# A change to a kernel

A Trainium2 kernel in Tile. Each change is traced through the code before it is run; then its result is given, and at the end why.

## The inputs

From the reference program:

~~~python
D_MODEL = 1024
BATCH = 1
SEQ = 512
DEPTH = 1
DEC_BATCH = 8
DEC_SEQ = 8
PAST_LEN = 4096
PAGE_SIZE = 128
SSM_INNER = D_MODEL
SSM_HEAD_DIM = 64
SSM_HEADS = SSM_INNER // SSM_HEAD_DIM
SSM_GROUPS = 2
SSM_STATE = 128
SSM_CONV = 4
SSM_CHUNK = 64
SSM_CONV_DIM = SSM_INNER + 2 * SSM_GROUPS * SSM_STATE
ML_HEADS = 4
ML_V_DIM = D_MODEL // ML_HEADS
ML_QK_DIM = ML_V_DIM // 2
ML_INNER = ML_HEADS * ML_V_DIM
ML_QK_WIDTH = ML_HEADS * ML_QK_DIM
ML_CHUNK = 64
MIX_WIDTH = SSM_INNER + ML_INNER
IN_WIDTH = SSM_INNER + SSM_CONV_DIM + SSM_HEADS + 2 * ML_QK_WIDTH + ML_INNER + 2 * ML_HEADS + ML_INNER
N_MEM = 256
X_HEADS = 4
X_HEAD_DIM = D_MODEL // X_HEADS
X_WIDTH = X_HEADS * X_HEAD_DIM
FFN_HIDDEN = ((8 * D_MODEL + 3 * 256 - 1) // (3 * 256)) * 256
EPS = 1e-6
kernel_name = 'hymba_ssd_mlstm_memxattn_step'
~~~

The reference program's inputs, by name, type and shape:

~~~text
x_prompt: float32 [1, 512, 1024]
x_sample: float32 [8, 8, 1024]
mem_prompt: float32 [1, 256, 1024]
state_ssm: float32 [1, 8, 16, 64, 128]
state_conv: float32 [1, 8, 3, 1536]
state_mlstm_c: float32 [1, 8, 4, 128, 256]
state_mlstm_n: float32 [1, 8, 4, 128]
state_mlstm_m: float32 [1, 8, 4]
cache_mem_k: float32 [1, 8, 256, 4, 256]
cache_mem_v: float32 [1, 8, 256, 4, 256]
g_pre_mix: float32 [1, 1024]
w_in: float32 [1, 1024, 5656]
conv_w: float32 [1, 4, 1536]
conv_b: float32 [1, 1536]
dt_bias: float32 [1, 16]
a_log: float32 [1, 16]
d_skip: float32 [1, 16]
g_ssm_out: float32 [1, 1024]
b_igate: float32 [1, 4]
b_fgate: float32 [1, 4]
g_mlstm_out: float32 [1, 1024]
w_out: float32 [1, 2048, 1024]
g_post_mix: float32 [1, 1024]
g_mem: float32 [1, 1024]
w_mem_k: float32 [1, 1024, 1024]
w_mem_v: float32 [1, 1024, 1024]
g_pre_x: float32 [1, 1024]
w_xq: float32 [1, 1024, 1024]
w_xo: float32 [1, 1024, 1024]
g_post_x: float32 [1, 1024]
g_pre_ffn: float32 [1, 1024]
w_gate: float32 [1, 1024, 2816]
w_up: float32 [1, 1024, 2816]
w_down: float32 [1, 2816, 1024]
g_post_ffn: float32 [1, 1024]
~~~

## The kernel

This version passes the check below. Parts that the changes do not touch are left out, as marked.

~~~python
from contextlib import ExitStack
import ml_dtypes
import numpy as np
import concourse.bacc as bacc
import concourse.bass as bass
import concourse.tile as tile
from concourse import mybir
from concourse.bass_utils import run_bass_kernel_spmd
F32 = mybir.dt.float32
F32R = mybir.dt.float32r
BF16 = mybir.dt.bfloat16
AF = mybir.ActivationFunctionType
ALU = mybir.AluOpType
AX = mybir.AxisListType
PSUM = bass.MemoryType.PSUM
P = 128
T = 576
# ... lines 18 to 20 left out
KT = 8
# ... lines 22 to 94 left out
def build(nc, tc, ctx, I, O):
    V, A, G, S, TE = nc.vector, nc.scalar, nc.gpsimd, nc.sync, nc.tensor
    mm = TE.matmul
    cp = ctx.enter_context(tc.tile_pool(name="const", bufs=1))
    wp = ctx.enter_context(tc.tile_pool(name="weights", bufs=1))
    big = ctx.enter_context(tc.tile_pool(name="big", bufs=1))
# ... lines 101 to 106 left out
    def SL(slot, name, dt=F32, shape=(P, KT, T)):
        return big.tile(list(shape), dt, name=name, tag="s%d" % slot, bufs=1)
# ... lines 109 to 134 left out
            raw = wp.tile([P, 1024], F32, name="raw", tag="raw", bufs=2)
# ... lines 136 to 139 left out
        hi, lo = [(pool or wp).tile([P, 1024], F32R, name=k, tag=k, bufs=NWX if pool else 3) for k in ("whi", "wlo")]
# ... lines 141 to 148 left out
    def split(hi, lo, src, eng=None):
        A.copy(hi, src)
        (eng or V).tensor_tensor(lo, src, hi.bitcast(F32), op=ALU.subtract)
# ... lines 152 to 169 left out
    pows, ssq_mm, rops, rows = [], [], [], []
    def rstd_cols(ssq, chunks, name, d=1024.0, alloc=None):
# ... lines 172 to 186 left out
        V.tensor_tensor(a, y, y, op=ALU.mult)
        V.scalar_tensor_tensor(a, a, -0.5, v, op0=ALU.mult, op1=ALU.mult)
        rops.append(V.scalar_tensor_tensor(r, a, 1.5, y, op0=ALU.add, op1=ALU.mult))
# ... lines 190 to 202 left out
        s = pool.tile([P, w], F32, name=name, tag="ssq", bufs=2)
        return s
    def add_sq(pool, ssq, src, j, w=T, eng=None, t0=0, q=None):
# ... lines 206 to 209 left out
                q = pool.tile([P, T if w > 320 else 320], F32, name="sq", tag="sq", bufs=2)
# ... lines 211 to 218 left out
    ml = stv.enter_context(tc.tile_pool(name="ml", bufs=1, reuse_waits="tile"))
# ... lines 220 to 241 left out
    wi = [[wp.tile([P, 1024], F32R, name=k, tag=k, bufs=3) for k in ("whi", "wlo")] for _ in range(2)]
    raws = [wp.tile([P, 1024], F32, name="raw", tag="raw", bufs=2) for _ in range(2)]
# ... lines 244 to 269 left out
    st = ExitStack()
    sp = st.enter_context(tc.tile_pool(name="startp", bufs=1, reuse_waits="tile"))
    ssqx = sp.tile([P, 640], F32, name="ssqx")
    G.memset(ssqx[:, T:640], 1.0)
    with tc.high_priority(offset=300), tc.issue_after(uhk.ins), tc.issue_after(ulk.ins):
# ... lines 275 to 279 left out
    with tc.issue_after(stop.ins), tc.high_priority(offset=300):
# ... lines 281 to 287 left out
    with tc.issue_after(last[0].ins), tc.issue_after(last[1].ins):
        w3 = split_w(I["win"][4], cut=1024)
    ps0.append([BP("ps_in")[:, :256], None])
    stop = gemm(ps0[3][0], [(*w3, KT)], U, UL, 0, 256)
    with tc.issue_after(stop.ins), tc.high_priority(offset=300):
        rstd_rows(rx, CHUNKS, rxb)
    st.close()
    def in_tile(i, evac, cut=CUT):
        if i < 5:
            for (t0, n), ps in zip(HALVES, ps0[i - 1]):
                if ps is None:
# ... lines 299 to 302 left out
        else:
            with tc.issue_after(pows[0].ins), tc.issue_after(rops[0].ins):
                w = split_w(I["win"][i], cut=cut, acc=True)
# ... lines 306 to 310 left out
    bcp = stb.enter_context(tc.tile_pool(name="bcp", bufs=1, reuse_waits="tile"))
# ... lines 312 to 314 left out
    gp_ = stgp.enter_context(tc.tile_pool(name="gates", bufs=1, reuse_waits="tile"))
# ... lines 316 to 321 left out
    def gate_tile():
        with tc.issue_after(rops[0].ins):
            hi, lo = split_w(I["win"][0], cut=1024)
        h3, l3 = [w.rearrange("p (k c) -> p k c", c=P) for w in (hi, lo)]
        V.tensor_copy(h3[:, :, 64:104], l3[:, :, 0:40])
        for t0, n in HALVES:
            ps = GP("ps_in")[:, :n]
            for k in range(KT):
                mm(ps[0:104, :], h3[:, k, 0:104], U(k, t0, n), start=k == 0, stop=k == KT - 1, skip_group_check=True)
                mm(ps[0:40, :], h3[:, k, 0:40], UL(k, t0, n), start=False, stop=k == KT - 1, skip_group_check=True)
# ... lines 332 to 335 left out
            A.activation(xc, xc, AF.Identity, bias=gb[0:40, :], scale=C32("sgn")[0:40, :])
    st = ExitStack()
    cv = st.enter_context(tc.tile_pool(name="conv", bufs=1, reuse_waits="tile"))
    convo = cv.tile([P, 12, 27], F32, name="convo")
    cst = cv.tile([P, 12, NB, 3], F32, name="cst")
    S.dma_start(cst, I["convst"])
    def conv_tile(j, dst):
# ... lines 343 to 356 left out
        A.activation(ac[:, 0:600], cb[:, 0:600], AF.Identity, scale=PAR("convw", 4 * j), bias=PAR("convb", j))
# ... lines 358 to 363 left out
    qk = SL(1, "qk")
# ... lines 365 to 375 left out
    st.close()
# ... lines 377 to 379 left out
    S.dma_start(rmask, I["rmask"])
# ... lines 381 to 385 left out
    A.activation(e1, e1, AF.Exp, scale=-1.0)
    pl = row("pl", 36)
    V.tensor_scalar(pl, e1, L1P[9], None, op0=ALU.mult)
    for k in range(8, -1, -1):
        V.scalar_tensor_tensor(pl, pl, L1P[k], e1, op0=ALU.add, op1=ALU.mult)
    V.scalar_tensor_tensor(pl, x36, 0.0, pl, op0=ALU.max, op1=ALU.add)
# ... lines 392 to 394 left out
    V.tensor_tensor_scan(cum, rmask, la, 0.0, op0=ALU.mult, op1=ALU.add)
    r4 = slice(32, 36)
    r1 = row("r1", 100)
    with tc.issue_after(pows[0].ins):
        G.memset(r1, 0.0)
    A.copy(r1[0:16, :], cum[0:16, :])
    A.copy(r1[32:48, :], pl[0:16, :])
    i2, mrw, mp = row("i2"), row("mrw", tag="xg"), row("mp", tag="pl")
    l2, gpr = row("l2", tag="e1"), row("gpr", tag="rmask")
    G.tensor_copy(l2[r4, :], la[r4, :])
    G.memset(l2[r4, TP:T:8], NEG)
# ... lines 406 to 409 left out
    V.tensor_tensor_scan(mrw[r4, :], l2[r4, :], i2[r4, :], 0.0, op0=ALU.add, op1=ALU.max)
# ... lines 411 to 415 left out
    V.tensor_tensor(sx[r4, :], cum[r4, :], mrw[r4, :], op=ALU.subtract)
    V.tensor_tensor(sx[r4, :], sx[r4, :], mp[r4, :], op=ALU.add)
    V.tensor_tensor(gpr[r4, :], ig[r4, :], cum[r4, :], op=ALU.subtract)
    V.tensor_tensor(gpr[r4, :], gpr[r4, :], mp[r4, :], op=ALU.subtract)
    r2 = row("r2", 4, tag="i2")
    A.copy(r1[64:68, :], gpr[r4, :])
    A.copy(r1[96:100, :], sx[r4, :])
    A.copy(r2, mrw[r4, :])
    V.tensor_copy(cdup, cum[0:16, TP:T].unsqueeze(1).to_broadcast([16, 2, TS]))
    A.copy(mrow, r2[:, TP:T])
    btt, d1t = row("btt", 48, BF16, tag="ig"), row("d1t", 48, tag="e1")
    for st_, src, n in ((cumst, cum[0:16, :], 16), (sxst, sx[r4, :], 4)):
# ... lines 428 to 432 left out
        V.tensor_tensor(d1, src, bt, op=ALU.subtract)
        V.tensor_copy(bt, d1)
        A.copy(st_[32:32 + n, :], bt)
        V.tensor_tensor(d1, d1, bt, op=ALU.subtract)
        A.copy(st_[64:64 + n, :], d1)
    with tc.high_priority(offset=1000):
        psc = MP("ps_ct")
        for c in range(4):
            TE.transpose(psc[:, c * 104:c * 104 + 100], r1[:, c * P:(c + 1) * P], ident[0:100, 0:100])
            TE.transpose(psc[:, c * 104 + 100:c * 104 + 104], r2[:, c * P:(c + 1) * P], ident[0:4, 0:4])
        A.copy(CT[:, 0:4, :], psc[:, 0:416].rearrange("p (c k) -> p c k", c=4))
        psc = MP("ps_ct2")
        TE.transpose(psc[:TS, 0:100], r1[:, TP:T], ident[0:100, 0:100])
        TE.transpose(psc[:TS, 100:104], r2[:, TP:T], ident[0:4, 0:4])
# ... lines 447 to 450 left out
        V.tensor_tensor(wend[:, 0:4, :], en[:, :, 0:16], CT[:, 0:4, 0:16], op=ALU.subtract)
# ... lines 452 to 456 left out
        V.tensor_tensor(wend[:TS, 4, :], pse[:TS, 0:16], CT[:TS, 4, 0:16], op=ALU.subtract)
# ... lines 458 to 462 left out
        A.activation(expnm, CT[:, 0:4, 100:104], AF.Exp, scale=-1.0)
        V.tensor_scalar(ncum, CT[:, 0:4, 0:16], -1.0, None, op0=ALU.mult)
    S.dma_start(O["mo"][:, 0:1], r2[:, 511:512])
    S.dma_start(O["mo"][:, 1:9], r2[:, 519:576:8])
    stgp.close()
    y = xs
    st = ExitStack()
    sd = st.enter_context(tc.tile_pool(name="ssd", bufs=1, reuse_waits="tile"))
    maskp4 = C16("maskp").unsqueeze(1).to_broadcast([P, 4, P])
    def ssd_prompt(g):
# ... lines 473 to 485 left out
        for c in range(4):
# ... lines 487 to 492 left out
            xdt.append(xd)
# ... lines 494 to 504 left out
            hs.append(h)
        S.dma_start(O["ssmp"][:, g * 512:(g + 1) * 512], hs[4].rearrange("p h k -> p (h k)"))
        for j in range(4):
# ... lines 508 to 510 left out
            for k in range(2):
# ... lines 512 to 520 left out
                lms.append(lm)
# ... lines 522 to 540 left out
    def stacks(pool, a, b, hb, nb=1):
# ... lines 542 to 547 left out
        V.tensor_tensor(sa_[l, :], a[r, :], sa_[r, :].bitcast(F32), op=ALU.subtract)
        A.copy(sb_[r, :], b[r, :])
        V.tensor_tensor(sb_[o, :], b[r, :], sb_[r, :].bitcast(F32), op=ALU.subtract)
# ... lines 551 to 553 left out
    sd = st2.enter_context(tc.tile_pool(name="ssds", bufs=1, side="right", reuse_waits="tile"))
# ... lines 555 to 579 left out
    for g in range(2):
# ... lines 581 to 587 left out
        V.tensor_tensor(lm, pb3[:TS], CT[:TS, 4, 8 * g:8 * g + 8].unsqueeze(2).to_broadcast([TS, 8, TS]), op=ALU.subtract)
        G.tensor_tensor(lm, lm, masks8, op=ALU.add)
# ... lines 590 to 607 left out
    for b in range(4):
        hns = [sd.tile([P, 16, 64], F32, name="h0", tag="t4", bufs=3) for _ in range(2)]
        for hb in range(2):
            S.dma_start(hns[hb], I["h0"][4 * hb + b])
# ... lines 612 to 617 left out
        for hb in range(2):
            bb, hn, (bst, xst) = 4 * hb + b, hns[hb], hbs[hb]
            bm = sd.tile([96, 256], F32R, name="bm", tag="bm", bufs=1)
            A.activation(bm, bst.bitcast(F32), AF.Copy, scale=C32("bmask")[:96, b:b + 1])
# ... lines 622 to 637 left out
    st.close()
    stb.close()
    zp = stv.enter_context(tc.tile_pool(name="zp", bufs=1, reuse_waits="tile"))
    for j in range(1, 8):
        qk_tile(j)
    vt4 = SL(2, "vt4", F32, (P, 4, 4, 258))
# ... lines 644 to 669 left out
    def v_evac(h):
        def ev(c, ps):
            if c < 4:
                for i in range(2):
                    A.activation(vt4[:, c + i, h, 0:256], ps[:, 256 * i:256 * i + 256], AF.Copy, scale=rx[:, c + i:c + i + 1])
            else:
                A.copy(vts[:TS, h, 0:256], ps[TS:P, 0:256])
                V.tensor_tensor(vts[:TS, h, 0:256], vts[:TS, h, 0:256], ps[:TS, 0:256], op=ALU.add)
                A.activation(vts[:TS, h, 0:256], vts[:TS, h, 0:256], AF.Copy, scale=rx[:TS, 4:5])
        return ev
    for h in range(4):
        gemm_tok(I["wv"][h], U, UL, CHUNKS, v_evac(h), True)
    st = ExitStack()
    mp_ = st.enter_context(tc.tile_pool(name="mlp", bufs=1, reuse_waits="tile"))
# ... lines 684 to 691 left out
        V.tensor_tensor(d, d, ex, op=ALU.max)
# ... lines 693 to 696 left out
        V.tensor_tensor(v, d, d, op=ALU.mult)
        V.tensor_tensor(v, v, ss, op=ALU.mult)
        V.tensor_scalar(v, v, 1.0 / 256.0, EPS, op0=ALU.mult, op1=ALU.add)
        G.tensor_tensor(yy, v, C32("nhalf")[:, :n4], op=ALU.pow)
        V.tensor_tensor(a, yy, yy, op=ALU.mult)
        V.scalar_tensor_tensor(a, a, -0.5, v, op0=ALU.mult, op1=ALU.mult)
        V.scalar_tensor_tensor(a, a, 1.5, yy, op0=ALU.add, op1=ALU.mult)
        V.tensor_tensor(a, a, d, op=ALU.mult)
# ... lines 705 to 721 left out
        V.tensor_tensor(dm, dm, pss, op=ALU.mult)
# ... lines 723 to 754 left out
    ms = st2.enter_context(tc.tile_pool(name="mls", bufs=1, side="right", reuse_waits="tile"))
# ... lines 756 to 765 left out
    G.tensor_tensor(ds_, ds_, masks4, op=ALU.add)
# ... lines 767 to 782 left out
    for hb in range(2):
# ... lines 784 to 789 left out
        for b in range(4):
            bb = 4 * hb + b
            c0 = ms.tile([P, 4, 258], F32, name="c0", tag="t4", bufs=3)
            S.dma_start(c0, I["c0"][bb])
# ... lines 794 to 797 left out
            A.activation(km, kst.bitcast(F32), AF.Copy, scale=C32("bmask")[:96, b:b + 1])
# ... lines 799 to 813 left out
        A.activation(ex, psx[:, 0:1], AF.Exp, scale=-1.0)
# ... lines 815 to 822 left out
    st.close()
    def tmp():
        return ml.tile([P, 512], F32, name="tmp", tag="tmp", bufs=2)
    def z_evac(j):
        def ev(t0, n, ps):
            t = tmp()[:, 0:n]
            V.tensor_tensor(ps, ps, rxb[:, t0:t0 + n], op=ALU.mult)
            A.activation(t, ps, AF.Tanh, scale=0.5)
            V.scalar_tensor_tensor(t, t, 1.0, ps, op0=ALU.add, op1=ALU.mult)
            yj = y[:, j, t0:t0 + n]
            V.scalar_tensor_tensor(yj, t, 0.5, yj, op0=ALU.mult, op1=ALU.mult)
            add_sq(None, ssqg[j // 4], yj, j % 4, n, t0=t0, q=t)
        return ev
    ssqg = [zp.tile([P, 640], F32, name="ssqg%d" % g) for g in range(2)]
    for g in range(2):
        G.memset(ssqg[g][:, T:640], 1.0)
    for j in range(8):
        in_tile(21 + j, z_evac(j))
    big0 = ctx.enter_context(tc.tile_pool(name="big0", bufs=1, side="right", reuse_waits="tile"))
    def SL0(name, dt=F32R):
        return big0.tile([P, KT, T], dt, name=name, tag="s0", bufs=1)
# ... lines 844 to 849 stand in the diff
        gn_rc[g] = ssqg[g], rstd_cols([ssqg[g]], CHUNKS, "rg%d" % g, 512.0, GP)
    def gn_apply(g):
        rb, rc = gn_rc[g]
        rb = rb[:, 0:T]
# ... lines 854 to 867 stand in the diff
    mixm_l = SL(4, "mixm_l", F32R)
    ogs = ml.tile([P, KT, TS], F32, name="ogs")
    def og_evac(j):
        def ev(t0, n, ps):
            t = tmp()[:, 0:n]
            V.tensor_tensor(t, ps, rxb[:, t0:t0 + n], op=ALU.mult)
            A.activation(t, t, AF.Tanh, scale=0.5)
            hm = qk[:, 4 * (j % 2) + j // 2, t0:t0 + 256]
            V.scalar_tensor_tensor(hm, t[:, 0:256], 1.0, hm, op0=ALU.add, op1=ALU.mult)
            if t0:
                G.tensor_copy(ogs[:, j, :], t[:, 256:320])
        return ev
# ... lines 880 to 889 left out
    ph = ctx.enter_context(tc.tile_pool(name="rows", bufs=1, reuse_waits="tile"))
    spb.close()
    pn.append(ctx.enter_context(tc.tile_pool(name="pn", bufs=1, space=PSUM, reuse_waits="tile")))
    def ssq_tile(name):
        ssq = ph.tile([P, 640], F32, name=name, tag="ssq", bufs=2)
# ... lines 895 to 905 left out
    def pre_parts(i, x, h_, l_, gain, js=range(8)):
        t0, n = HALVES[i]
        c = slice(t0, t0 + n)
        for j in js:
            A.activation(h_[:, j, c], x[:, j, c], AF.Copy, scale=PAR(gain, j))
            V.scalar_tensor_tensor(l_[:, j, c], x[:, j, c], PAR(gain, j), h_[:, j, c].bitcast(F32),
                                   op0=ALU.mult, op1=ALU.subtract)
    def pre_sums(i, x, ssq, js=range(8)):
        t0, n = HALVES[i]
        for j in js:
            add_sq(ph, ssq, x[:, j, t0:t0 + n], j, n, t0=t0)
# ... lines 917 to 919 left out
        rstd_rows(rc, HCHUNKS[i], rb, B1)
        return rc
    def rb_tile(name):
        return ph.tile([P, T], F32, name=name, tag="rb", bufs=2)
    recent = {}
    def weights(key, src, n=1024, pool=None, cut=CUT, acc=False):
        for kept in recent.values():
            for k, w in kept:
                if k == key:
                    return w
        kept = recent.setdefault(pool, [])
        kept.append((key, split_w(src, n, cut, acc, pool)))
        if len(kept) > (NWX if pool else 3):
            kept.pop(0)
        return kept[-1][1]
    f = SL(5, "f_mix")
    st = ExitStack()
    at = st.enter_context(tc.tile_pool(name="attn", bufs=1, reuse_waits="tile"))
    PRE = [("xo", 0), ("xo", 1), ("g", 0), ("u", 0), ("g", 1), ("u", 1), ("g", 2), ("u", 2), ("g", 4), ("g", 5), ("u", 4),
           ("u", 5)]
    pre = dr.tile([P, len(PRE), 1024], F32, name="pre")
    evs, ahead = [], []
    def presplit(n):
        while ahead:
            n_, c, t_ = ahead.pop(0)
            h_ = at.tile([P, 1024], F32R, name="preh", tag="prh", bufs=1)
            with tc.issue_after(evs[-1].ins):
                A.copy(h_[:, c], t_[:, c])
            V.tensor_tensor(t_[:, c], t_[:, c], h_[:, c].bitcast(F32), op=ALU.subtract)
            G.dma_start(pre[:, n_, c], t_[:, c])
        for _ in range(n):
            n_ = turns.pop(0)
            k, j = PRE[n_]
            c = slice(512 if j == 5 else 0, 1024)
            t_ = at.tile([P, 1024], F32, name="prel", tag=("pr", "prl", "mv")[n_ % 3], bufs=1)
# ... lines 955 to 961 stand in the diff
        def __init__(s, j):
            s.j = j
            s.r1 = wp.tile([P, 1024], F32, name="raw", tag="raw", bufs=2)
# ... lines 965 to 985 stand in the diff
            fh, fl = ((s.h1, s.l1), (s.h2, s.l2), (s.h3, s.l3), (s.h4, s.l4))[w // 2]
            c0 = 4 * (w % 2)
            for k in range(4):
                c = slice((c0 + k) * P, (c0 + k + 1) * P)
                mm(ps, fh[:, c], b[0][:, k, :], start=start and k == 0, stop=False, skip_group_check=True)
                mm(ps, fh[:, c], b[1][:, k, :], start=False, stop=False, skip_group_check=True)
                m = mm(ps, fl[:, c], b[0][:, k, :], start=False, stop=k == 3, skip_group_check=True)
            return m
        def out(s, a, i):
            return f[:, s.j + a, EH[i]]
        def keep(s, a, i, ps):
# ... lines 997 to 1021 stand in the diff
            hm, g_ = qk[:, 4 * (j % 2) + j // 2, EH[i]], ghalf[:, j:j + 1]
# ... lines 1023 to 1054 stand in the diff
            V.scalar_tensor_tensor(memh[:, 1, k, :], memraw[:, k, :], PAR("g_mem", k), memh[:, 0, k, :].bitcast(F32),
                                   op0=ALU.mult, op1=ALU.subtract)
            add_sq(ph, ssqm, memraw[:, k, :], k, 256)
    rmem = {}
    def memory_norm():
        rmem[0] = rstd_cols([ssqm], CHUNKS[:2], "rmem", alloc=B1)
        rstd_rows(rmem[0], CHUNKS[:2], rmem_b, B1)
    def o2_evac(j):
        def ev(t0, n, ps):
            fj = f[:, j, t0:t0 + n]
            V.tensor_tensor(fj, fj, ps, op=ALU.add)
            add_sq(ph, ssq, fj, j, n, t0=t0)
            evs.append(A.activation(fj, fj, AF.Copy, scale=PAR("g_pmix", j)))
        return ev
    def out2(j, i):
        return gemm2([(*weights(("o", j), I["wout"][j, 1], cut=1024), KT)], act(mixm_h), act(mixm_l), o2_evac(j), "ps_o2", [i])
    rb, rb2 = rb_tile("po_rb"), rb_tile("p2_rb")
    ssq2 = ssq_tile("ssq2")
    def wm_split(i):
        split_w(I["wmk"][6 + i] if i < 2 else I["wmv"][3][:, i - 2, :], to=wm[i])
    def chain2(i, js):
# ... lines 1076 to 1086 stand in the diff
            S.dma_start(memraw[:, k:k + 2, :], I["memT"][:, k:k + 2, :])
    out2(0, 1)
    out2(1, 1)
    presplit(2)
    wmh, wml = SL0("wmh").rearrange("p k t -> p (k t)"), SL(2, "wml", F32R).rearrange("p k t -> p (k t)")
    wm = [(wmh[:, 1024 * i:1024 * i + 1024], wml[:, 1024 * i:1024 * i + 1024]) for i in range(4)]
    wm_split(0)
    wm_split(1)
    for j in range(2, 4):
        out2(j, 1)
        out2(j, 0)
        presplit(2 * (j < 3))
        memory(range(4 * j - 8, 4 * j - 4))
        wm_split(j)
    memory_norm()
    x = SL(1, "x1")
    S.dma_start(x[:, 0:4, :], I["xT"][:, 0:4, :])
    S.dma_start(x[:, 4:8, :], I["xT"][:, 4:8, :])
    for j in range(4, 8):
        out2(j, 1)
    m = out2(7, 0)
    with tc.issue_after(m.ins):
        rc = rstd_cols([ssq], HCHUNKS[1], "po1", alloc=B0)
    m = out2(6, 0)
    with tc.issue_after(m.ins):
        rstd_rows(rc, HCHUNKS[1], rb, B0)
    u2h = SL(3, "u2h", F32R)
    u2l = SL(4, "u2l", F32R)
    chain2(1, range(0, 4))
    out2(5, 0)
# ... lines 1117 to 1123 stand in the diff
    def mem_key(h, ws=None):
        mk = aq.tile([P, 2, 2, 256], F32R, name="mk", tag="mk", bufs=1)
        mo = aq.tile([P, 2, 256], F32, name="mko", tag="mo", bufs=2)
        for kk in range(2):
            ps = GP("ps_mk")[:, 0:256]
            m = gemm(ps, [(*(ws[kk] if ws else split_w(I["wmk"][2 * h + kk])), KT)], mem_act(0), mem_act(1), 0, 256)
            V.tensor_tensor(mo[:, kk, :], ps, rmem_b, op=ALU.mult)
            split(mk[:, 0, kk, :], mk[:, 1, kk, :], mo[:, kk, :], None if ws else G)
        S.dma_start(O["mk"][:, 2 * h:2 * h + 2, :], mo)
        return (mk, m) if ws else mk
    def mem_value(h, ws=None):
        mv = at.tile([P, 2, 2, 256], F32R, name="mv", tag="mv", bufs=1)
        mo = aq.tile([P, 2, 256], F32, name="mvo", tag="mo", bufs=2)
        def ev(_, ps):
            for c in range(2):
                A.activation(mo[:, c, :], ps[:, c * 256:(c + 1) * 256], AF.Copy, scale=rmem[0][:, c:c + 1])
            split(mv[:, 0], mv[:, 1], mo)
            S.dma_start(O["mv"][:, :, h * 256:(h + 1) * 256], mo)
        m = gemm_tok(I["wmv"][h], mem_act(0), mem_act(1), CHUNKS[:2], ev, units=ws)
        return (mv, m) if ws else mv
    qh = SL0("qh")
    ql = SL(2, "ql", F32R)
    qsm = aq.tile([P, 8, TS], F32, name="qsm")
    def xq(j, i):
        return gemm2([(*weights(("xq", j), I["wxq"][j], cut=1024 if i else CUT), KT)], act(u2h), act(u2l), q_evac(j), "ps_xq", [i])
    def q_evac(j):
        def ev(t0, n, ps):
            c = slice(t0, t0 + 256)
            A.copy(qh[:, j, c], ps[:, 0:256])
            V.tensor_tensor(ql[:, j, c], ps[:, 0:256], qh[:, j, c].bitcast(F32), op=ALU.subtract)
# ... lines 1154 to 1157 left out
    scol = aq.tile([P, 4], F32, name="scol")
    nscol = aq.tile([P, 4], F32, name="nscol")
# ... lines 1160 to 1162 left out
    def attn_scores(h, mk):
        pr = at.tile([P, 4, 256], F32, name="pr", tag="pr", bufs=1)
        mx = aq.tile([P, 4], F32, name="mx", tag="mx", bufs=2)
        sm = aq.tile([P, 4], F32, name="sm", tag="sm", bufs=2)
        for tp in range(2):
            pss = MP("ps_at")
            for t2 in range(2):
                t = 2 * tp + t2
                o = pss[:, t2 * 256:(t2 + 1) * 256]
# ... lines 1172 to 1179 left out
            for t2 in range(2):
                t = 2 * tp + t2
                A.activation(pr[:, t, :], pss[:, t2 * 256:(t2 + 1) * 256], AF.Exp, scale=scol[:, t:t + 1],
# ... lines 1183 to 1188 left out
    def attn_values(h, pr, mv):
        prh = at.tile([P, 2, 512], F32R, name="prh", tag="prh", bufs=1)
        prl = at.tile([P, 2, 512], F32R, name="prl", tag="prl", bufs=1)
        for m in range(2):
# ... lines 1193 to 1195 left out
            split(prh[:, m, :], prl[:, m, :], pst)
        for dv in range(2):
# ... lines 1198 to 1204 left out
            split(oh[:, j, 0:TP], ol[:, j, 0:TP], pso)
    kv = [s5[:, 1024 * i:1024 * i + 1024] for i in range(3)]
    turn = [0]
    def cached(src):
        t_ = kv[turn[0] % len(kv)].rearrange("p (h m) -> p h m", h=4)
        turn[0] += 1
        S.dma_start(t_, src)
        return t_
    def pick(dst, hb, src, lhs, name):
        for pair in range(2):
            ps = (B0, B1)[pair](name)
            for b2 in range(2):
                b = 2 * pair + b2
                o = ps[:, 256 * b2:256 * b2 + 256]
                for d in range(2):
                    t_ = cached(src[4 * hb + b, :, d])
                    for h in range(4):
                        mm(o[32 * h:32 * h + 32, :], lhs(h, d), t_[:, h, :], start=d == 0, stop=d == 1,
# ... lines 1223 to 1230 left out
    def attn_samples_k(hb):
        pr, pt = s5[:, 3072 + 256 * hb:3328 + 256 * hb], s5[:, 3584 + 256 * hb:3840 + 256 * hb]
        pick(pr, hb, I["kc"], lambda h, d: qsm[:, 2 * h + d, 32 * hb:32 * hb + 32], "ps_sa")
        mx = aq.tile([P, 1], F32, name="mxs")
        sm = aq.tile([P, 1], F32, name="sms")
        V.reduce_max(mx, pr, axis=AX.X)
        V.tensor_scalar(mx, mx, -1.0 / 16.0, None, op0=ALU.mult)
        A.activation(pr, pr, AF.Exp, scale=1.0 / 16.0, bias=mx, accum_out=sm)
        V.reciprocal(sm, sm)
        V.tensor_scalar(pr, pr, sm, None, op0=ALU.mult)
# ... lines 1241 to 1244 left out
    def attn_samples_v(hb):
        pt, ot = s5[:, 3584 + 256 * hb:3840 + 256 * hb], s5[:, 4096 + 256 * hb:4352 + 256 * hb]
        tt = slice(TP + 32 * hb, TP + 32 * hb + 32)
        pick(ot, hb, I["vc"], lambda h, m: pt[:, m * P + 32 * h:m * P + 32 * h + 32], "ps_os")
# ... lines 1249 to 1255 left out
        V.tensor_tensor(ol4, p4, oh4.bitcast(F32), op=ALU.subtract)
# ... lines 1257 to 1259 left out
    mv, m = mem_value(3, wm[2:])
# ... lines 1261 to 1292 left out
        pr = attn_scores(h, mk)
# ... lines 1294 to 1301 left out
    st.close()
    bx = ctx.enter_context(tc.tile_pool(name="bx", bufs=1, reuse_waits="tile"))
    wxs = ExitStack()
    wx = wxs.enter_context(tc.tile_pool(name="wx", bufs=1, reuse_waits="tile"))
    f = SL(4, "f_xo")
    ssq = ssq_tile("ssqxo")
    def xo(j, i, pool=None):
        t0, n = EHALVES[i]
        ps, w = GP("ps_xo")[:, :n], weights(("xo", j), I["wxo"][j], pool=pool, cut=1024)
        def step(k0, k1):
# ... lines 1312 to 1314 left out
            add_sq(ph, ssq, ps, j if i == 0 else XO1.index(j), n, t0=t0)
            return m, A.activation(f[:, j, t0:t0 + n], ps, AF.Copy, scale=PAR("g_postx", j))
        return step
    u3h = SL(3, "u3h", F32R)
    u3l = SL(5, "u3l", F32R)
# ... lines 1320 to 1328 left out
    def at_(p, fn, *a):
        plan.append((p, len(plan), lambda: fn(*a)))
    W, B = {}, {}
    def load(key, src):
        W[key] = wp.tile([P, 1024], F32, name="raw", tag="raw", bufs=2)
        S.dma_start(W[key], src)
    def cast(key, low, pool=None):
        hi, lo = [(pool or wp).tile([P, 1024], F32R, name=k, tag=k, bufs=NWX if pool else 3) for k in ("whi", "wlo")]
# ... lines 1337 to 1341 left out
    def low3(u):
        hi, lo = w3[:, 2 * u, :], w3[:, 2 * u + 1, :]
        V.tensor_tensor(lo, W["gu"[u], 3], hi.bitcast(F32), op=ALU.subtract)
        W["gu"[u], 3] = hi, lo
    def product(key, bank, i, k, xh, xl, order=None):
        t0, n = EHALVES[i]
        if k == 0:
            B[key, i] = bank[0]("ps_" + bank[1])[:, :n]
# ... lines 1350 to 1362 left out
        V.tensor_tensor(a, y, y, op=ALU.mult)
        V.scalar_tensor_tensor(a, a, -0.5, v, op0=ALU.mult, op1=ALU.mult)
        V.scalar_tensor_tensor(r, a, 1.5, y, op0=ALU.add, op1=ALU.mult)
# ... lines 1366 to 1382 left out
        V.tensor_tensor(c, c, o, op=ALU.add)
# ... lines 1384 to 1393 left out
    def low(i, j):
        V.tensor_tensor(u3l[:, j, E[i]], f[:, j, E[i]], u3h[:, j, E[i]].bitcast(F32), op=ALU.subtract)
# ... lines 1396 to 1405 left out
    def xo_evac(n_, j):
        ps = B[("xo", j), 1]
        q = ph.tile([P, 320], F32, name="sq", tag="sq", bufs=2)[:, :288]
        A.activation(q if n_ else ssq[:, E[1]], ps, AF.Square)
        A.activation(f[:, j, E[1]], ps, AF.Copy, scale=PAR("g_postx", j))
# ... lines 1411 to 1415 left out
    for n_, j in enumerate(XO1):
# ... lines 1417 to 1432 left out
    H = []
# ... lines 1434 to 1437 left out
    def hidden(j, i):
        if not H:
            H.extend((SL0("hh0"), SL(2, "hl0", F32R)))
        split(H[0][:, j, E[i]], H[1][:, j, E[i]], ct[:, (j + i) % 2, :])
# ... lines 1442 to 1460 left out
    for n_, (key, p) in enumerate(order):
        src = I[{"xo": "wxo", "g": "wgate", "u": "wup"}[key[0]]][key[1]]
# ... lines 1463 to 1469 left out
    def minus(out, a, b):
        V.tensor_tensor(out, a, b, op=ALU.subtract)
    blocks = {}
    def parts(n_):
        k = 5 if n_ < 3 else 1
        if k not in blocks:
            blocks[k] = bx.tile([P, 16, 288], F32R, name="b5", tag="b5") if k == 5 else SL(1, "b1", F32R, (P, 16, 288))
        return [blocks[k][:, 4 * m:4 * m + 4, :] for m in ((2, 3), (0, 1), (0, 1), (2, 3))[n_ - 1]]
    def high(n_, src):
        A.copy(parts(n_)[0], src)
    def lows(n_, src):
        hi, lo = parts(n_)
        V.tensor_tensor(lo, src, hi.bitcast(F32), op=ALU.subtract)
    b11, b21, b22 = [[t_[:, 4 * k:4 * k + 4, c] for t_ in (u3h, u3l)] for k, c in ((0, E[0]), (1, E[0]), (1, E[1]))]
    for p, out, a, b in ((17.1, B11, B12, B11), (17.5, B12, B22, B12), (17.95, B22, B22, B11), (18.4, B21, B21, B22)):
        at_(p, minus, out, a, b)
    for n_, p, q, src in ((3, 17.95, 18.8, B12), (4, 18.85, 19.25, B21), (1, 21.05, 21.45, B11), (2, 21.5, 22.3, B22)):
# ... lines 1487 to 1491 left out
    def K3(t_):
        return t_.rearrange("p (k c) -> p k c", c=P)
    class Pair:
        def __init__(s, j, up, hh, hl):
            s.j, s.up, s.hh, s.hl = j, up, hh, hl
            s.src = I["wup" if up else "wgate"]
            s.r1 = wp.tile([P, 1024], F32, name="raw", tag="raw", bufs=2)
            S.dma_start(s.r1, s.src[j])
        def load(s):
            s.r2 = fp.tile([P, 1024], F32, name="rawx", tag="rawx", bufs=2)
            S.dma_start(s.r2, s.src[s.j + 1])
            s.l1 = fp.tile([P, 1024], F32R, name="wacc", tag="wacc", bufs=2)
            s.low(s.l1, s.r1, s.j)
        def low(s, out, raw, j, c=slice(0, 1024)):
            if ("gu"[s.up], j) in PRE:
                G.dma_start(out, pre[:, PRE.index(("gu"[s.up], j)), c])
            else:
                A.activation(out, raw, AF.Copy, scale=-1.0)
                G.dma_start(out, s.src[j, :, c], accum_op=ALU.add)
        def high1(s):
            s.h1 = wp.tile([P, 1024], F32R, name="whi", tag="whi", bufs=3)
            A.copy(s.h1, s.r1)
        def sums(s):
            V.tensor_tensor(sw[:, LB], s.r2[:, LA], s.r2[:, LB], op=ALU.add)
            V.tensor_tensor(sw[:, LA], sw[:, LB], s.r1[:, LA], op=ALU.subtract)
        def parts2(s):
            s.h2, s.l2 = [wp.tile([P, 1024], F32R, name=k, tag=k, bufs=3) for k in ("whi", "wlo")]
            split(s.h2, s.l2, sw)
        def diffs(s):
            V.tensor_tensor(s.r2[:, LA], s.r1[:, LA], s.r2[:, LA], op=ALU.subtract)
            V.tensor_tensor(s.r1[:, LB], s.r1[:, LB], sw[:, LA], op=ALU.subtract)
        def place3(s):
            s.h3, s.l3 = [wp.tile([P, 1024], F32R, name=k, tag=k, bufs=3) for k in ("whi", "wlo")]
            s.low(s.l3[:, LA], s.r2[:, LB], s.j + 1, LB)
        def parts3(s):
            s.h4, s.ls = [t_[:, 0:4, 288 + P * s.up:416 + P * s.up] for t_ in (u3h, u3l)]
            A.copy(s.h3, s.r2)
            V.tensor_tensor(s.ls, K3(s.r2[:, LA]), K3(s.h3[:, LA]).bitcast(F32), op=ALU.subtract)
        def parts4(s):
            split(s.h4, K3(s.l3[:, LB]), K3(s.r1[:, LB]))
        def factor(s, w):
            if w == 6:
                return s.h4, K3(s.l3[:, LB])
            t_ = [getattr(s, k + "123"[w // 2]) for k in "hl"]
            c = LB if w % 2 else LA
            return K3(t_[0][:, c]), s.ls if w == 4 else K3(t_[1][:, LA if w == 5 else c])
        def prepare(s):
            for step in (s.load, s.place3, s.high1, s.sums, s.parts2, s.diffs, s.parts3, s.parts4):
                step()
        def bank(s):
            return (MP if s.up else GP)("ps_u" if s.up else "ps_g")[:, :288]
        def mul(s, ps, w, b, start=True):
            fh, fl = s.factor(w)
            for k in range(4):
                wh, wl = fh[:, k, :], fl[:, k, :]
                mm(ps, wh, b[0][:, k, :], start=start and k == 0, stop=False, skip_group_check=True)
                mm(ps, wh, b[1][:, k, :], start=False, stop=False, skip_group_check=True)
                m = mm(ps, wl, b[0][:, k, :], start=False, stop=k == 3, skip_group_check=True)
            return m
        def done(s, a, i, ps, more=None):
            g = gates(s.j)[a][i]
            if not s.up:
                if more is not None:
                    V.tensor_tensor(g, ps, more, op=ALU.add)
                A.activation(g, ps if more is None else g, AF.Silu)
                return
            if more is not None:
                t_ = ct[:, 1, :]
                V.tensor_tensor(t_, ps, more, op=ALU.add)
                ps = t_
            V.tensor_tensor(g, g, ps, op=ALU.mult)
            k = (s.j + a) % 8
            split(s.hh[:, k, E[i]], s.hl[:, k, E[i]], g)
        def early(s):
            s.x, y = s.bank(), s.bank()
            s.mul(s.x, 0, b11)
            c = cc[:, 0:288]
            A.copy(c, s.x)
            s.mul(y, 1, b21)
            s.done(0, 0, y, c)
        def mid(s):
            s.mul(s.x, 2, parts(2), False)
            s.c2, c3 = ct[:, 0, :], cc[:, 288:576]
            s.ev2 = A.copy(s.c2, s.x)
            s.z = s.bank()
            s.mul(s.z, 3, parts(1))
            s.mul(s.x, 4, parts(3), False)
            s.ev3 = A.copy(c3, s.x)
            s.done(1, 1, s.z, c3)
        def late(s):
            s.mul(s.x, 5, parts(4), False)
            s.done(1, 0, s.x)
            s.mul(s.z, 6, b22, False)
            s.done(0, 1, s.z, s.c2)
    def pairs(js, hh, hl, last=None):
        for j in js:
            for up in range(2):
                if last and j == 4:
                    continue
                with tc.issue_after((pp[1].ev2 if up else pp[0].ev3).ins) if j == 6 else ExitStack():
                    p = Pair(j, up, hh, hl)
                    p.prepare()
                p.early()
                if last:
                    last.late()
                p.mid()
                last = p
        return last
    def down_part(c, nk, j, i, ps, w, k0, k1):
        t0, n = HALVES[i]
        return gemm(ps, [(*w, nk)], act(hh), act(hl), t0, n, k0, k1)
    def down_chunk(c, nk, order, last, w_of, evac):
# ... lines 1604 to 1608 left out
        for n_, (j, i) in enumerate(order[:3]):
            down_part(c, nk, j, i, get(j, i), w_of(j), 0, n1)
            if n_ == 0:
                last.late()
        for n_, (j, i) in enumerate(order):
# ... lines 1614 to 1623 left out
    for n_ in range(2):
        at_(14.0 + n_ / 10, lambda n_: pp.append(Pair(4, n_, *H)), n_)
    for p, n_, step in ((19.05, 0, "load"), (19.1, 1, "load"), (21.9, 0, "sums"), (22.05, 0, "high1"), (22.6, 0, "diffs"),
                        (23.0, 0, "place3"), (23.05, 0, "parts2"), (23.9, 1, "sums"), (24.1, 0, "parts3"),
                        (24.45, 0, "parts4"), (24.48, 0, "early"), (24.97, 1, "high1"), (25.0, 0, "mid"),
                        (25.4, 1, "diffs"), (26.05, 1, "parts2"), (26.48, 1, "early"), (27.5, 0, "late"),
                        (28.05, 1, "place3"), (28.1, 1, "parts3"), (28.45, 1, "parts4"), (28.5, 1, "mid")):
        at_(p, lambda n_, step: getattr(pp[n_], step)(), n_, step)
    plan.sort()
    with tc.manual_schedule(engines={TE.engine, A.engine, V.engine, G.engine, S.engine}):
# ... lines 1634 to 1637 left out
        fp = ctx.enter_context(tc.tile_pool(name="ffn", bufs=1, reuse_waits="tile"))
        gt = fp.tile([P, 8, 288], F32, name="gt")
        sw = fp.tile([P, 1024], F32, name="sw")
# ... lines 1641 to 1644 left out
    hh, hl = H
    f2 = SL(4, "f_ffn")
    for c, (js, ev) in enumerate((((4, 6), ev_first), ((8, 10, 12, 14), ev_add))):
        if c:
            hh, hl = SL0("hh%d" % c), SL(2, "hl%d" % c, F32R)
        last = pairs(js, hh, hl, None if c else pp[1])
        w_of = lambda j: weights(("d", j, c), I["wdown"][j, :, 1024 * c:1024 * c + 1024], cut=1024)
        down_chunk(c, 8, [(j, i) for j in range(8) for i in (1, 0)], last, w_of, ev)
    hh, hl = SL0("hh2"), SL(2, "hl2", F32R)
    last = pairs((16, 18, 20), hh, hl)
    wdh = SL(1, "wdh", F32R, (P, 6, 768))
    wdl = bx.tile([P, 16, 288], F32R, name="wdl", tag="b5").rearrange("p a b -> p (a b)").rearrange("p (j c) -> p j c", c=768)
    x2 = SL(3, "x2")
# ... lines 1658 to 1660 left out
    def w_of(j):
        if j not in kept:
            src = I["wdown"][j, :, 2048:2816]
            raw = fp.tile([P, 1024], F32, name="rawx", tag="rawx", bufs=2) if j % 2 else None
            kept[j] = split_w(src, 768, 768, raw=raw, to=None if j > 5 else (wdh[:, j, :], wdl[:, j, :]))
        return kept[j]
    def down_evac(n_, j, i, ps, m):
        t0, n = HALVES[i]
        fj = f2[:, j, t0:t0 + n]
        V.tensor_tensor(fj, fj, ps, op=ALU.add)
        e = add_sq(ph, ssqf, fj, n_, n, t0=t0)
        A.activation(fj, fj, AF.Copy, scale=PAR("g_postffn", j))
# ... lines 1673 to 1690 left out
        V.tensor_tensor(a, y, y, op=ALU.mult)
        V.scalar_tensor_tensor(a, a, -0.5, v, op0=ALU.mult, op1=ALU.mult)
        V.scalar_tensor_tensor(r, a, 1.5, y, op0=ALU.add, op1=ALU.mult)
# ... lines 1694 to 1704 left out
        V.tensor_tensor(fj, fj, tail[j], op=ALU.add)
        if j:
            squares[j] = ph.tile([P, 320], F32, name="sq", tag="sq", bufs=2)[:, :256]
        A.activation(squares[j] if j else ssqf[:, 0:256], fj, AF.Square)
        A.activation(fj, fj, AF.Copy, scale=PAR("g_postffn", j))
# ... lines 1710 to 1714 left out
        V.tensor_tensor(c, c, o, op=ALU.add)
# ... lines 1716 to 1728 left out
    parts = [(c, d) for c in range(2) for d in range(2)]
# ... lines 1730 to 1735 left out
    def x_rows(i):
        if i % 2 == 0:
            xr.append(wp.tile([P, 2, 4, P], F32, name="raw", tag="raw", bufs=2))
# ... lines 1739 to 1745 left out
        V.scalar_tensor_tensor(o, ft[i], rc, o, op0=ALU.mult, op1=ALU.add)
# ... lines 1747 to 1749 left out
        (A if i in (1, 3) else S).dma_start(O["y0"][c, :, 4 * d:4 * d + 4, :], xt[i][0])
# ... lines 1751 to 1835 left out
    mv = r["mv"].transpose(1, 0, 2).reshape(1, 1, 256, 4, 256)
# ... lines 1837 to 1848 left out
def kernel(**inputs):
    arrays = pack(inputs)
    nc = bacc.Bacc("TRN2", target_bir_lowering=False, num_devices=1)
    I = {k: nc.dram_tensor(k, v.shape, mybir.dt.from_np(v.dtype), kind="ExternalInput").ap() for k, v in arrays.items()}
# ... lines 1853 to 1858 left out
~~~

## The check

Each version is built for the chip and then run in the instruction-level simulator with its race detector on. The run must end, and the outputs must be finite and agree with the reference within bounds. A version can fail by a data race, a semaphore race, a deadlock, NaN or inf, wrong values, a read of memory that it has not written, or a refusal by the build. The simulator fills memory that was never written with NaN and refuses most reads of bytes that still belong to an earlier tile. Tile gives a tile its slot at its first write; tiles of one tag take their slots in the order in which the code first writes them, while other ready work may be reordered; a deadlock over slots is found when the kernel is built.

## Change 1, to the kernel above

~~~diff
--- before.py
+++ after.py
@@ -844,6 +844,7 @@
     wk = ExitStack()
     wq = wk.enter_context(tc.tile_pool(name="wq", bufs=1, side="right", reuse_waits="tile"))
     mixs_h = SL0("mixs_h")
+    traw = SL(2, "traw")
     mixs_l = SL(2, "mixs_l", F32R)
     gn_rc = {}
     def gn_stats(g):
@@ -854,14 +855,17 @@
         rstd_rows(rc, CHUNKS, rb, GP)
         for j in range(4 * g, 4 * g + 4):
             V.scalar_tensor_tensor(y[:, j, :], y[:, j, :], PAR("g_ssm", j), rb, op0=ALU.mult, op1=ALU.mult)
-        if g == 0:
-            split(*ablock(0, 0), Y[0][0])
-            G.tensor_tensor(Y[0][0], Y[0][1], Y[0][0], op=ALU.subtract)
-            split(*ablock(0, 1), Y[0][0])
+        if g:
+            G.tensor_tensor(Y[0][1], Y[1][1], Y[0][1], op=ALU.subtract)
+            G.tensor_tensor(t2, Y[0][1], Y[0][0], op=ALU.add)
+            G.tensor_tensor(t1, Y[1][1], t2, op=ALU.subtract)
     EH = [slice(t0, t0 + n) for t0, n in EHALVES]
     Y = [[y[:, 4 * k:4 * k + 4, c] for c in EH] for k in range(2)]
-    def ablock(k, i):
-        return [t_[:, 4 * k:4 * k + 4, EH[i]] for t_ in (mixs_h, mixs_l)]
+    def blk(t_, k, i):
+        return t_[:, 4 * k:4 * k + 4, EH[i]]
+    t2, t1 = blk(traw, 1, 0), blk(traw, 0, 1)
+    P11, PT2 = [[blk(mixs_h, k, i) for i in range(2)] for k in range(2)]
+    PT1, PT4 = [[blk(mixs_l, 0, 0), blk(mixs_l, 1, 1)], [blk(mixs_l, 1, 0), blk(mixs_l, 0, 1)]]
     def cblock(k, i):
         return [t_[:, 4 * k:4 * k + 4, EH[i]] for t_ in (mixm_h, mixm_l)]
     mixm_h = SL(3, "mixm_h", F32R)
@@ -955,7 +959,6 @@
             G.dma_start(t_[:, c], I[{"xo": "wxo", "g": "wgate", "u": "wup"}[k]][j][:, c])
             ahead.append((n_, c, t_))
     turns = list(range(len(PRE)))
-    memh = at.tile([P, 2, KT, 256], F32R, name="memhl")
     rmem_b = at.tile([P, 256], F32, name="rmem_b")
     ssqm, ssq = ssq_tile("ssqm"), ssq_tile("ssqo")
     class Mix:
@@ -965,21 +968,21 @@
             s.r2 = wq.tile([P, 1024], F32, name="rawx", tag="rawx", bufs=2)
             for m, r in enumerate((s.r1, s.r2)):
                 loads.append(S.dma_start(r, I["wout"][j + m, 0]))
-            s.h1, s.l1 = s.parts()
+            s.h1, s.l1 = s.parts(wp, 3)
             split(s.h1, s.l1, s.r1)
             t_ = wq.tile([P, 1024], F32, name="sw", tag="sw")
             G.tensor_tensor(t_[:, QB], s.r2[:, QA], s.r2[:, QB], op=ALU.add)
             G.tensor_tensor(t_[:, QA], t_[:, QB], s.r1[:, QA], op=ALU.subtract)
-            s.h2, s.l2 = s.parts()
+            s.h2, s.l2 = s.parts(wq, 2)
             split(s.h2, s.l2, t_)
             G.tensor_tensor(s.r2[:, QA], s.r1[:, QA], s.r2[:, QA], op=ALU.subtract)
-            s.h3, s.l3 = s.parts()
+            s.h3, s.l3 = s.parts(wp, 3)
             split(s.h3, s.l3, s.r2)
             G.tensor_tensor(s.r1[:, QB], s.r1[:, QB], t_[:, QA], op=ALU.subtract)
             s.h4, s.l4 = [wq.tile([P, 512], F32R, name=k, tag=k) for k in ("h4", "l4")]
             split(s.h4, s.l4, s.r1[:, QB])
-        def parts(s):
-            return [wp.tile([P, 1024], F32R, name=k, tag=k, bufs=3) for k in ("whi", "wlo")]
+        def parts(s, pool, bufs):
+            return [pool.tile([P, 1024], F32R, name=k, tag=k, bufs=bufs) for k in ("whi", "wlo")]
         def bank(s):
             return (MP if s.j % 4 else GP)("ps_o1")[:, :288]
         def mul(s, ps, w, b, start=True):
@@ -997,25 +1000,33 @@
             evs.append(A.copy(s.out(a, i), ps))
         def plus(s, a, i, ps):
             V.tensor_tensor(s.out(a, i), s.out(a, i), ps, op=ALU.add)
-        def early(s):
-            s.x, z = s.bank(), s.bank()
-            s.mul(s.x, 0, ablock(0, 0))
+        def first(s):
+            s.x = s.bank()
+            s.mul(s.x, 0, P11)
             s.keep(0, 0, s.x)
-            s.mul(z, 1, ablock(1, 0))
+        def second(s):
+            z = s.bank()
+            s.mul(z, 1, cblock(1, 0))
             s.plus(0, 0, z)
-        def mid(s):
-            s.mul(s.x, 2, cblock(1, 0), False)
+        def third(s):
+            s.mul(s.x, 2, PT2, False)
             s.keep(0, 1, s.x)
+        def fourth(s):
             s.z = s.bank()
-            s.mul(s.z, 3, ablock(0, 1))
-            s.mul(s.x, 4, cblock(1, 1), False)
+            s.mul(s.z, 3, PT1)
+        def fifth(s):
+            s.mul(s.x, 4, cblock(0, 1), False)
             s.keep(1, 1, s.x)
             s.plus(1, 1, s.z)
         def late(s):
-            s.mul(s.x, 5, cblock(0, 1), False)
+            s.mul(s.z, 6, cblock(1, 1), False)
+            s.plus(0, 1, s.z)
+            s.mul(s.x, 5, PT4, False)
             s.keep(1, 0, s.x)
-            s.mul(s.z, 6, ablock(1, 1), False)
-            s.plus(0, 1, s.z)
+        def mid(s):
+            s.third()
+            s.fourth()
+            s.fifth()
     QA, QB = slice(0, 512), slice(512, 1024)
     def mixm(k, i):
         for j in range(4 * k, 4 * k + 4):
@@ -1023,32 +1034,38 @@
             h_, l_ = mixm_h[:, j, EH[i]], mixm_l[:, j, EH[i]]
             A.activation(h_, hm, AF.Copy, scale=g_)
             V.scalar_tensor_tensor(l_, hm, g_, h_.bitcast(F32), op0=ALU.mult, op1=ALU.subtract)
-    split(*ablock(1, 0), Y[1][0])
-    V.tensor_tensor(Y[0][0], Y[1][1], Y[0][0], op=ALU.subtract)
-    split(*cblock(1, 0), Y[0][0])
-    G.tensor_tensor(Y[1][0], Y[1][0], Y[0][0], op=ALU.subtract)
-    V.tensor_tensor(Y[0][1], Y[1][1], Y[0][1], op=ALU.subtract)
-    split(*cblock(1, 1), Y[0][1])
-    pr_ = [Mix(0)]
-    pr_[0].early()
-    split(*cblock(0, 1), Y[1][0])
-    split(*ablock(1, 1), Y[1][1])
-    pr_.append(Mix(2))
-    pr_[1].early()
+    split(*P11, Y[0][0])
+    ms_ = [Mix(0)]
+    ms_[0].first()
+    split(*PT2, t2)
+    ms_.append(Mix(2))
+    ms_[1].first()
+    ms_[0].third()
+    split(*PT1, t1)
+    ms_[1].third()
+    ms_[0].fourth()
+    split(*cblock(1, 0), Y[1][0])
+    G.tensor_tensor(Y[1][0], Y[1][0], t2, op=ALU.subtract)
+    split(*cblock(0, 1), Y[0][1])
+    ms_[1].fourth()
+    ms_[0].second()
+    split(*cblock(1, 1), Y[1][1])
+    ms_[1].second()
+    split(*PT4, Y[1][0])
     presplit(2)
-    pr_[0].mid()
-    pr_[0].late()
-    pr_[1].mid()
+    ms_[0].fifth()
+    ms_[0].late()
+    ms_[1].fifth()
     mixm(0, 0)
     for n_ in (2, 3):
         presplit(2)
-        pr_.append(Mix(2 * n_))
-        pr_[n_].early()
-        pr_[n_ - 1].late()
-        pr_[n_].mid()
+        ms_.append(Mix(2 * n_))
+        ms_[n_].first()
+        ms_[n_].second()
+        ms_[n_ - 1].late()
+        ms_[n_].mid()
     presplit(2)
     mixm(1, 0)
-    mixm(1, 1)
     def memory(ks):
         for k in ks:
             A.activation(memh[:, 0, k, :], memraw[:, k, :], AF.Copy, scale=PAR("g_mem", k))
@@ -1076,11 +1093,14 @@
         for j in js:
             post_add(i, f, x, rb, [j], False)
             pre_parts(i, x, u2h, u2l, "g_prex", [j])
+    ms_[3].late()
+    mixm(0, 1)
+    mixm(1, 1)
     out2(0, 0)
-    pr_[3].late()
     out2(1, 0)
-    mixm(0, 1)
     wk.close()
+    aq = st.enter_context(tc.tile_pool(name="attn2", bufs=1, reuse_waits="tile"))
+    memh = aq.tile([P, 2, KT, 256], F32R, name="memhl")
     memraw = SL(1, "memraw", F32, (P, KT, 256))
     for k in range(0, 8, 2):
         with tc.issue_after(loads[-1].ins):
@@ -1117,7 +1137,6 @@
     chain2(1, range(4, 8))
     out2(4, 0)
     rc2 = {}
-    aq = st.enter_context(tc.tile_pool(name="attn2", bufs=1, reuse_waits="tile"))
     s5 = SL(5, "kva", F32, (P, 4608))
     def mem_act(i):
         return lambda k, t0, n: memh[:, i, k, t0:t0 + n]
~~~

### Trace

1. The diff, hunk by hunk.
- Hunk 1: adds `traw = SL(2, "traw")`, F32, tag s2 of `big`, bufs=1, between `vt4` and `mixs_l` in that tag.
- Hunk 2: `gn_apply(1)` now writes `Y[0][1]`, `t2` and `t1` on GpSimd; the `g == 0` splits go; `P11`, `PT2` are views of `mixs_h` (tag s0), `PT1`, `PT4` views of `mixs_l` (tag s2).
- Hunk 3: `memh` leaves pool `at`.
- Hunk 4: `h2`, `l2` move to `wq`, tags whi/wlo, bufs=2; `h1`, `h3` stay in `wp`, bufs=3.
- Hunk 5: `early`/`mid` become `first` to `fifth`; `late` swaps its products; PSUM banks from `MP`/`GP`.
- Hunk 6: new order of splits and Mix steps; `mixm(1, 1)` leaves.
- Hunk 7: `ms_[3].late()`, `mixm(0, 1)`, `mixm(1, 1)` before `out2(0, 0)`; pool `aq` opens earlier and holds `memh`.
- Hunk 8: the old opening of `aq` goes.

2. The blocks. The widths are 288 (`bank` is `[:, :288]`), so each block is [128, 4, 288]. Call the entry values A = Y[0][0], B = Y[0][1], C = Y[1][0], D = Y[1][1]. In `gn_apply(1)` both groups are scaled, provided `gn_apply(0)` came first; the calls are left out. Then Y[0][1] = D−B, `t2` = D−B+A, `t1` = D−t2 = B−A. `t2` is rows 4:8, half 0 of `traw`; `t1` is rows 0:4, half 1. They are disjoint and each is written before it is read. All operands are SBUF, F32, on GpSimd, which is legal.

3. Does each product get the operand it had? Old: w0 A; w1 C; w2 D−(B−A); w3 B−A; w4 D−B; w5 C−(D−B+A); w6 D. New: w0 `P11` = A; w1 `cblock(1, 0)` = C; w2 `PT2` = t2 = D−B+A; w3 `PT1` = t1; w4 `cblock(0, 1)` = D−B; w5 `PT4` = C−t2, split after `G.tensor_tensor(Y[1][0], Y[1][0], t2, ...)`; w6 `cblock(1, 1)` = D. All seven match. `P11` takes `mixs_h` rows 0:4 with both halves as high and low part, `PT2` rows 4:8; `PT1` and `PT4` cover the four blocks of `mixs_l` without overlap.

4. Order of the evacuations. `out(0,0)`: keep in `first`, plus in `second`. `out(0,1)`: keep in `third`, plus in `late` after w3+w6 in `s.z`. `out(1,1)`: keep then plus in `fifth`, with `s.z` holding w3 only. `out(1,0)`: keep after w0+w2+w4+w5 in `s.x`. The values agree with the old sequence.

5. Tag s2 has one slot. Does `mixs_l` need it while `traw` is still to be read? First writes: `traw` in `gn_apply(1)`, `mixs_l` in `split(*PT1, t1)`. With the `g == 0` branch gone no printed line writes `mixs_l` earlier. So `traw` takes the slot after `vt4`, and `mixs_l` takes it after the release of `traw`, which depends on all accessors of `traw`.

6. The accessors of `traw`, in code order: the two GpSimd writes; the read of `t2` for `t1`; `split(*PT2, t2)` into `mixs_h`; `split(*PT1, t1)`; `G.tensor_tensor(Y[1][0], Y[1][0], t2, ...)`. The fifth expands by `split(hi, lo, src)` to `A.copy(blk(mixs_l, 0, 0), t1)` and `V.tensor_tensor(blk(mixs_l, 1, 1), t1, hi.bitcast(F32), ...)`.

7. Following that line. `A.copy(hi, t1)` is the first write of `mixs_l`, so it needs the slot. The slot is free only when every reader of `traw` is done. The copy is itself such a reader, and so is the VectorE subtract, which also needs `hi` from the copy. The copy waits for the release, the release waits for the copy. No reordering of ready work opens this: it is one instruction reading the old holder and writing the new holder of a single slot.

8. Can the two tiles share the slot piecewise? The layout suggests that intent. Both are (128, 8, 576) with 4-byte elements. `t1` lies at block (0,1), `PT1` writes (0,0) and (1,1), which `traw` never uses. `t2` lies at (1,0), and `PT4` writes (1,0) and (0,1) only after the last reads of `t2` and `t1`. At byte level nothing collides. They remain two tiles, though: `SL` calls `big.tile(..., tag="s%d" % slot, bufs=1)` each time, a tile gets its whole slot at its first write, and a release depends on all accessors. `big` is opened as `tc.tile_pool(name="big", bufs=1)`; whether disjoint blocks of its one slot might still be shared remains a doubt here. On the printed lines the cycle of step 7 stands.

9. Weight slots in `wp`, three each of whi/wlo. Mix(0) takes two (h1, h3), Mix(2) h1 the third. Mix(2) h3 needs one of these three slots to come free; the first in code order is that of Mix(0) h1, read by w0 in `first` and w1 in `ms_[0].second()`. That call is coded later, but its product reads `cblock(1, 0)` and Mix(0) h1 and l1 and writes a bank; the first use of Mix(2) h3 in a product is `ms_[1].fifth()`, after it. ScalarE and VectorE work that `second` needs can be moved ahead as ready work. Mix(4) h1 waits for Mix(2) h1 or Mix(0) h3, both finished earlier in code; Mix(4) h3 likewise. In `wq` h2 of Mix(4) waits for `ms_[0].fourth()`, earlier. `h4` has one slot: Mix(2) h4 waits for `ms_[0].late()`, and `sw` is freed by the subtract on `s.r1[:, QB]`. No cycle arises here apart from step 7, on which `fourth` depends through `PT1`.

10. PSUM. Mix(0) uses `GP`: x, z (`fourth`) and the z of `second` are live together, three banks; Mix(2) has three of `MP`. The old order held two per Mix. The bufs of `GP` and `MP` are left out, so this cannot be settled; with two slots `ms_[0].second()` would wait on `fifth`/`late`, whose `plus` and h1 chain could form a second cycle.

11. Reuse of `mixm_h`/`mixm_l`. `mixm(0, 0)` writes block (0,0), unused by the products. `mixm(1, 0)` follows `ms_[3].second()`, the last reader of `cblock(1, 0)`. `mixm(0, 1)` and `mixm(1, 1)` follow `ms_[3].late()`, after `fifth` and w6. `out2(0, 0)` finds both half-0 blocks and `out(0,0)` written.

12. Space. `wq` grows by 2 tags × 2 × 4096 = 16384 bytes per partition; `memh`, 2×8×256×4 = 16384 bytes, leaves `at` and opens after `wk.close()`. The peak is level. `memory(...)` writes `memh` after `aq` opens; `aq` closes with `st` before `at`.

13. Weighing. Values, operands and space hold. The slot cycle on tag s2 at `split(*PT1, t1)` is certain on every schedule if slots pass whole, and it should be found when the kernel is built; the PSUM count of step 10 is only possible and would be of the same kind. The forecast is a deadlock.

Verdict before the run: it deadlocks (chance of passing: 12 in 100).

### Result

The version deadlocked.

~~~text
DeadlockException: Deadlock detected!
Tile mixs_l_4265 (needed by I-4980, InstTensorCopy from kernel.py::150) is waiting for a slot of tag 's2' of pool 'big' (bufs=1); all of that tag's slots are held by traw_4264.
Tile rawx_5268 (needed by I-5270, InstDMACopy from kernel.py::970) is waiting for a slot of tag 'rawx' (without tag= or offset=, a tile's tag is its name) of pool 'wq' (bufs=2); all of that tag's slots are held by rawx_4929, rawx_5137.
Tile raw_5267 (needed by I-5269, InstDMACopy from kernel.py::970) is waiting for a slot of tag 'raw' (without tag= or offset=, a tile's tag is its name) of pool 'weights' (bufs=2); all of that tag's slots are held by raw_4928, raw_5136.
Tile whi_4944 (needed by I-4946, InstTensorCopy from kernel.py::150) is waiting for a slot of tag 'whi' (without tag= or offset=, a tile's tag is its name) of pool 'weights' (bufs=3); all of that tag's slots are held by whi_4891, whi_4903, whi_4932.
Tile f_mix_4875 (needed by I-4925, InstTensorCopy from kernel.py::1000) is waiting for a slot of tag 's5' of pool 'big' (bufs=1); all of that tag's slots are held by xs_94.
Tile h4_4949 (needed by I-4951, InstTensorCopy from kernel.py::150) is waiting for a slot of tag 'h4' (without tag= or offset=, a tile's tag is its name) of pool 'wq' (bufs=1); all of that tag's slots are held by h4_4908.
Tile prel_5134 (needed by I-5135, InstDMACopy from kernel.py::959) is waiting for a slot of tag 'pr' of pool 'attn' (bufs=1); all of that tag's slots are held by prel_5058.
Tile prel_5263 (needed by I-5264, InstDMACopy from kernel.py::959) is waiting for a slot of tag 'prl' of pool 'attn' (bufs=1); all of that tag's slots are held by prel_5060.
Tile prel_5265 (needed by I-5266, InstDMACopy from kernel.py::959) is waiting for a slot of tag 'mv' of pool 'attn' (bufs=1); all of that tag's slots are held by prel_5132.
[cut]
~~~

## Trying a fix

Step 7 found this fault: `mixs_l_4265`, needed by I-4980 at line 150, waits on tag 's2', held by `traw_4264`, which that copy itself reads. A repair must store both differences outside s2; `Y[0][0]` is spare once `P11` is split. The message is cut.

~~~diff
--- before.py
+++ after.py
@@ -845,5 +845,4 @@
     wq = wk.enter_context(tc.tile_pool(name="wq", bufs=1, side="right", reuse_waits="tile"))
     mixs_h = SL0("mixs_h")
-    traw = SL(2, "traw")
     mixs_l = SL(2, "mixs_l", F32R)
     gn_rc = {}
@@ -858,11 +857,8 @@
         if g:
             G.tensor_tensor(Y[0][1], Y[1][1], Y[0][1], op=ALU.subtract)
-            G.tensor_tensor(t2, Y[0][1], Y[0][0], op=ALU.add)
-            G.tensor_tensor(t1, Y[1][1], t2, op=ALU.subtract)
     EH = [slice(t0, t0 + n) for t0, n in EHALVES]
     Y = [[y[:, 4 * k:4 * k + 4, c] for c in EH] for k in range(2)]
     def blk(t_, k, i):
         return t_[:, 4 * k:4 * k + 4, EH[i]]
-    t2, t1 = blk(traw, 1, 0), blk(traw, 0, 1)
     P11, PT2 = [[blk(mixs_h, k, i) for i in range(2)] for k in range(2)]
     PT1, PT4 = [[blk(mixs_l, 0, 0), blk(mixs_l, 1, 1)], [blk(mixs_l, 1, 0), blk(mixs_l, 0, 1)]]
@@ -1038,13 +1034,15 @@
     ms_ = [Mix(0)]
     ms_[0].first()
-    split(*PT2, t2)
+    G.tensor_tensor(Y[0][0], Y[0][1], Y[0][0], op=ALU.add)
+    split(*PT2, Y[0][0])
     ms_.append(Mix(2))
     ms_[1].first()
     ms_[0].third()
-    split(*PT1, t1)
+    split(*cblock(1, 0), Y[1][0])
+    G.tensor_tensor(Y[1][0], Y[1][0], Y[0][0], op=ALU.subtract)
+    G.tensor_tensor(Y[0][0], Y[1][1], Y[0][0], op=ALU.subtract)
+    split(*PT1, Y[0][0])
     ms_[1].third()
     ms_[0].fourth()
-    split(*cblock(1, 0), Y[1][0])
-    G.tensor_tensor(Y[1][0], Y[1][0], t2, op=ALU.subtract)
     split(*cblock(0, 1), Y[0][1])
     ms_[1].fourth()
~~~

With `traw` gone, `mixs_l` follows `vt4` in s2 and its first write reads only `y`. `Y[0][0]` holds t2 after the `P11` split and t1 after C−t2 is formed, so all seven operands keep their values. No split of `y` needs a product, so `xs` can give s5 to `f_mix`. No space is added. The left-out bank counts of `GP` and `MP`, and the Mix weight order, could still hide a second deadlock. Chance of passing: 76 in 100.

The patched version passed the check.

The pass confirms that the slot cycle was the fault and that the left-out banks hide no second deadlock here. The patch cures it for the check, was not run on a chip, and gives up forming both temporaries in `gn_apply(1)`. "A repair must store both differences outside s2" is too strong: `traw` could hold t2 if its last read came before the first write of `mixs_l`.

## Why change 1 failed

The rule comes from Tile's slot handling: a tile takes its slot at its first write, as the check states, and a tag with `bufs=1` passes that slot whole, after the last access to its holder. So no instruction may read the holder while first writing the next tile. Before the change, s2 had no `traw`, and the differences were formed in place in `y`.

On a chip. The build stops while the instructions are being ordered, so no program exists and nothing reaches a chip.

The trace in hindsight. Step 7 decided it, on steps 5 and 6.

Step 9 looked at the weight tags, but the trace did not look at tag s5. `SL(5, "f_mix")` takes the slot of `xs`, that is `y`, which is read until `split(*PT4, Y[1][0])`. The `keep` copies in `first` and `third` wait for it. That wait follows from step 7, since the `PT4` split writes `mixs_l` and cannot run while s2 is stuck. The patched version keeps `f = SL(5, "f_mix")` and passes, so the wait was no fault of its own: no split of `y` needs a product.

The doubt of step 8 is settled for these two tiles: disjoint blocks did not let them share the slot. Step 10 feared a second cycle over PSUM banks. The patched version leaves the bank calls and the order of the Mix steps as they were and passes, so none arises there. Step 2 rested on the left-out `gn_apply` calls; the outputs of the patched version agree with the reference.

To carry over. When a change adds a tile to a tag with bufs=1, or moves an access to such a tile, list every access to the earlier tile and check that none is, or depends on, the first write of the next tile of that tag. Disjoint blocks within the two tiles do not help, since the slot passes whole.
